# A change to a kernel

A Trainium2 kernel in raw Bass. Each change is traced through the code before it is run; then its result is given, and at the end why.

## The inputs

From the reference program:

~~~python
D_MODEL = 1024
BATCH = 1
SEQ = 512
DEPTH = 2
CHUNK = 64
D_FF = 2816
FFN_RES = 0.5
D_CONV = D_MODEL // 2
CONV_A_WIDTH = 31
N_HEADS_B = 8
HEAD_DIM = 64
D_ATTN = N_HEADS_B * HEAD_DIM
Q_BLOCK = 128
CONV_C_WIDTH = 3
D_SHORT = D_MODEL
N_EVEN = (DEPTH + 1) // 2
N_ODD = DEPTH // 2
D_IN_EVEN = 2 * D_CONV + 3 * D_ATTN + N_HEADS_B
D_IN_ODD = 3 * D_SHORT
EPS = 1e-6
kernel_name = "hybrid_conformer_fox_shortconv_trunk"
_drawn_inputs = setup_inputs
def setup_inputs(seed: int = 0) -> dict:
    key = jax.random.key(seed)
    ks = iter(jax.random.split(key, 32))
    f32 = jnp.float32
    def nrm(shape, fan_in):
        return jax.random.normal(next(ks), shape, f32) * (fan_in ** -0.5)
    def gain(shape):
        return 1.0 + 0.02 * jax.random.normal(next(ks), shape, f32)
    return {
        "x": jax.random.normal(next(ks), (BATCH, SEQ, D_MODEL), f32),
        "ffn1_norm": gain((DEPTH, D_MODEL)),
        "ffn1_w_gate": nrm((DEPTH, D_MODEL, D_FF), D_MODEL),
        "ffn1_w_up": nrm((DEPTH, D_MODEL, D_FF), D_MODEL),
        "ffn1_w_down": nrm((DEPTH, D_FF, D_MODEL), D_FF),
        "mix_norm": gain((DEPTH, D_MODEL)),
        "ffn2_norm": gain((DEPTH, D_MODEL)),
        "ffn2_w_gate": nrm((DEPTH, D_MODEL, D_FF), D_MODEL),
        "ffn2_w_up": nrm((DEPTH, D_MODEL, D_FF), D_MODEL),
        "ffn2_w_down": nrm((DEPTH, D_FF, D_MODEL), D_FF),
        "ev_w_in": nrm((N_EVEN, D_MODEL, D_IN_EVEN), D_MODEL),
        "ev_b_f": jax.random.uniform(next(ks), (N_EVEN, N_HEADS_B), f32, 1.0, 5.0),
        "ev_conv_w": nrm((N_EVEN, CONV_A_WIDTH, D_CONV), CONV_A_WIDTH),
        "ev_conv_b": 0.01 * jax.random.normal(next(ks), (N_EVEN, D_CONV), f32),
        "ev_conv_norm": gain((N_EVEN, D_CONV)),
        "ev_q_norm": gain((N_EVEN, HEAD_DIM)),
        "ev_k_norm": gain((N_EVEN, HEAD_DIM)),
        "ev_w_out": nrm((N_EVEN, D_CONV + D_ATTN, D_MODEL), D_CONV + D_ATTN),
        "od_w_in": nrm((N_ODD, D_MODEL, D_IN_ODD), D_MODEL),
        "od_conv_w": nrm((N_ODD, CONV_C_WIDTH, D_SHORT), CONV_C_WIDTH),
        "od_w_out": nrm((N_ODD, D_SHORT, D_MODEL), D_SHORT),
    }
def setup_inputs(seed=0):
    import zlib
    import numpy as np
    out = dict(_drawn_inputs(seed))
    spreads = {}
    factors = {'ffn1_norm': 3.495,
     'ffn2_norm': 4.824,
     'ev_conv_b': 5.274,
     'ev_conv_norm': 4.657,
     'ev_q_norm': 8.0,
     'ev_k_norm': 8.0}
    for name, (base, spread) in spreads.items():
        noise = np.random.default_rng([zlib.crc32(name.encode()), seed]).standard_normal(out[name].shape)
        drawn = base * np.exp(spread * noise) if base else spread * noise
        out[name] = __import__('jax').numpy.asarray(drawn.astype(out[name].dtype))
    for name, factor in factors.items():
        out[name] = (out[name] * factor).astype(out[name].dtype)
    return out
~~~

## The kernel

This version passes the check below. Parts that the changes do not touch are left out, as marked.

~~~python
import math
from contextlib import ExitStack
import concourse.bass as bass
from concourse import mybir
P = 128
BANKS = 8
EPS = 1e-6
MASKED = -1.0e30
class Phase:
    def __init__(self, kind, units, row_tiles, **more):
        self.kind, self.units, self.row_tiles = kind, units, row_tiles
        self.groups = units // 4
# ... lines 13 to 33 left out
def trunk(nc, t_in, out):
# ... lines 35 to 37 left out
    _, S, D = x_in.shape
    FF = t_in["ffn1_w_gate"].shape[2]
    CONV = t_in["ev_conv_w"].shape[2]
    TAPS = t_in["ev_conv_w"].shape[1]
    TAPS_C = t_in["od_conv_w"].shape[1]
    HEADS = t_in["ev_b_f"].shape[1]
    HD = t_in["ev_q_norm"].shape[1]
    ATT = HEADS * HD
    KD, KF, TB = D // P, FF // P, S // P
    CB, AB = CONV // P, ATT // P
    HALF = KF // 2
    QK = 2 * AB
# ... lines 50 to 83 left out
    ROW = 4 * S
# ... lines 85 to 88 left out
    H = room(2 * KF * ROW)
# ... lines 90 to 93 left out
    GATE, ACTED, SCALED, HID = room(2 * ROW), room(2 * ROW), room(ROW), room(ROW)
# ... lines 95 to 100 left out
    cum = own("cum", [HEADS, S])
    WIDE = 2 * P
# ... lines 103 to 127 left out
    VAT = H + 4 * AB * ROW
    v_hi, v_lo = at("v_hi", [P, TB, ATT], f32r, VAT), at("v_lo", [P, TB, ATT], f32r, VAT + TB * ATT * 4)
    wf_hi, wf_lo = at("wf_hi", [P, KD, P], f32r, VAT), at("wf_lo", [P, KD, P], f32r, VAT + KD * P * 4)
    CAT = VAT + 2 * TB * ATT * 4
    cat_hi, cat_lo = at("cat_hi", [P, KD, S], f32r, CAT), at("cat_lo", [P, KD, S], f32r, CAT + KD * ROW)
    conv = at("conv", [P, CB, S], f32, CAT)
    qk_raw = at("qk_raw", [P, QK, S], f32, CAT + KD * ROW)
    AIN = CAT + 2 * KD * ROW
    a_in = at("a_in", [P, CB, S], f32, AIN)
    assert AIN + CB * ROW <= H + 2 * KF * ROW
# ... lines 138 to 141 left out
    assert HID == SCALED + ROW
    NORM_AT = H + (AB + 2) * ROW
    h_rough, h_corr = at("h_rough", [2 * HEADS, S], f32, NORM_AT), at("h_corr", [2 * HEADS, S], f32, NORM_AT + ROW)
    h_mean, h_log = (at(name, [2 * HEADS, S], f32, H + (2 * AB + 2 + n) * ROW)
                      for n, name in enumerate(("h_mean", "h_log")))
    head_rstd = [at(f"head_rstd{n}", [2 * HEADS, S], f32, H + (4 * AB - 2 + n) * ROW)
                 for n in range(2)]
    head_fan = [at(f"head_fan{n}", [2 * HEADS, AB, P], f32, off) for n, off in enumerate((VAT + 2 * KD * P * 4, AIN))]
    qk_nrm = at("qk_nrm", [P, 2, S], f32, ACTED)
    lf = [at(f"lf{i}", [HEADS, S], f32, H + (AB + i) * ROW) for i in range(4)]
# ... lines 152 to 155 left out
    row_sel = at("row_sel", [P, HEADS, P], f32r, GATE)
    cum_r, ncum_r = at("cum_r", [P, S], f32r, SCALED), at("ncum_r", [P, S], f32r, HID)
    HALF_ROWS = [TB, TB // 2]
    PT = [XG + 2 * sum(HALF_ROWS) * WIDE * 4 * par for par in range(2)]
    pt_hi = [[at(f"pt_hi{par}{c}", [P, HALF_ROWS[c], WIDE], f32r, PT[par] + c * 2 * TB * WIDE * 4)
              for c in range(2)] for par in range(2)]
    pt_lo = [[at(f"pt_lo{par}{c}", [P, HALF_ROWS[c], WIDE], f32r,
                 PT[par] + c * 2 * TB * WIDE * 4 + HALF_ROWS[c] * WIDE * 4) for c in range(2)] for par in range(2)]
    NPR = 8
    PROBS_B = PT[1] + 2 * sum(HALF_ROWS) * WIDE * 4
    assert PROBS_B + NPR // 2 * ROW <= XG + 2 * KD * ROW
    probs_a, probs_b = (at(name, [P, NPR // 2, S], f32, off)
                        for name, off in (("probs_a", CAT + KD * ROW), ("probs_b", PROBS_B)))
    y_hi, y_lo = at("y_hi", [P, KD, S], f32r, H), at("y_lo", [P, KD, S], f32r, H + KD * ROW)
    c_in = at("c_in", [P, KD, S], f32, H + 2 * KD * ROW)
    c_out = at("c_out", [P, KD, S], f32, H + 3 * KD * ROW)
    fin = at("fin", [P, 2, S], f32, XG)
# ... lines 173 to 186 stand in the diff
    CHUNKS = PAIRS // 2
    INV_AT, TURN_AT, PT_AT, PV_AT, OUT_AT = 1, 2, 3, 5, 8
    STEPS = TB * (AB - 1) + OUT_AT + 2
    NEXT_SPLIT = (12, 14)
    def every(t, offset, period, count):
        n = (t - offset) // period
        return n if t >= offset and (t - offset) % period == 0 and n < count else None
    def tile_of(i):
# ... lines 195 to 201 stand in the diff
    SRC = {"h": (h_hi, h_lo), "y": (y_hi, y_lo)}
    def raws(ap):
        return ap.bitcast(f32)
    with ExitStack() as ctx:
        bank = [ctx.enter_context(nc.psum_tensor(f"bank{i}", [P, S], f32)) for i in range(BANKS)]
# ... lines 207 to 227 left out
        step = sem("step")
# ... lines 229 to 231 left out
        lf_abs, lf_exp, lf_log, cum_ready = (
            sem("lf_abs"), sem("lf_exp"), sem("lf_log"), sem("cum_ready"))
        cum_cleared, cumhi_ready, cumlo_ready = sem("cum_cleared"), sem("cumhi_ready"), sem("cumlo_ready")
        a_rstd, conv_moved, v_done = sem("a_rstd"), sem("conv_moved"), sem("v_done")
# ... lines 236 to 239 left out
        qk_mean, qk_root, qk_rstd, qk_fanned = sem("qk_mean"), sem("qk_root"), sem("qk_rstd"), sem("qk_fanned")
        qk_scaled, qkhi_ready, qklo_ready = sem("qk_scaled"), sem("qkhi_ready"), sem("qklo_ready")
        vhi_ready, vlo_ready = sem("vhi_ready"), sem("vlo_ready")
        scores_done, max_ready, exp_done = sem("scores_done"), sem("max_ready"), sem("exp_done")
        probs_turned, pthi_ready, ptlo_ready, pv_done = (
            sem("probs_turned"), sem("pthi_ready"), sem("ptlo_ready"), sem("pv_done"))
        ohi_ready, olo_ready = sem("ohi_ready"), sem("olo_ready")
        conv_done, a_sq, a_added, a_sum = sem("conv_done"), sem("a_sq"), sem("a_added"), sem("a_sum")
# ... lines 248 to 331 left out
        def _(pool):
# ... lines 333 to 344 left out
            pool.wait_ge(sel_ready, 1 + 2 * QK)
            pool.memset(raws(mask_r[:, :]), 0.0).then_inc(mask_cleared, 1)
# ... lines 347 to 361 left out
            def add_taps(n):
                for m in range(pool_taps[0], min(pool_taps[0] + n, TAPS * len(ACT_TILES))):
                    b, shift = ACT_TILES[m // TAPS], m % TAPS
                    if shift == 0:
                        continue
                    p = m - m // TAPS - 1
                    pool.wait_ge(tap_made, m + 1)
                    if p:
                        pool.wait_ge(tap_added, p)
                    pool.tensor_tensor(conv[:, b, shift:S], conv[:, b, shift:S], tap_prod[:, p % NPROD, 0:S - shift],
                                       ALU.add).then_inc(tap_added, 1)
                pool_taps[0] += n
            def gates(ph):
                pool.wait_ge(rstd_ready, ph.norm + 1)
                n = ph.units // 2
                def one(f, par):
# ... lines 378 to 384 left out
                    pool.tensor_tensor(scaled[:, :], src[:, par, :], rstd[:, :], ALU.mult).then_inc(gate_ready, 1)
# ... lines 386 to 396 left out
            for ph in phases:
                if ph.norm == 0 and ph.kind == "pair":
                    add_squares(0)
                if ph is A_GATE:
                    pool.wait_ge(unit_done, ph.unit0)
                    pool.memset(raws(wf_hi[:, :, :]), 0.0).then_inc(wf_cleared, 1)
                    pool.memset(raws(wf_lo[:, :, :]), 0.0).then_inc(wf_cleared, 1)
                if ph.kind == "pair":
                    gates(ph)
                if ph.kind == "single":
                    with pool.Fori(0, KD) as f:
                        pool.wait_ge(conv3_done, f + 1)
                        tile = c_out[:, bass.ds(f, 1), :]
                        pool.tensor_tensor(tile, tile, rstd[:, :].unsqueeze(1), ALU.mult).then_inc(y_gated, 1)
                if ph is A_GATE:
                    pool.wait_ge(pair_out, ph.pair0 + CB)
                    for n in range(2):
                        pool.memset(head_fan[n][:, :, :], 0.0).then_inc(fan_ready, 1)
                    pool.wait_ge(fan_ready, 2)
                    for n in range(2):
                        for half in range(2):
                            view = head_fan[n][:, half::2, :].rearrange("r j (a c) -> r j a c", a=2)
                            pool.affine_select(out=view, in_=view, compare_op=ALU.not_equal, fill=1.0,
                                               base=-2 * (half * AB + n * AB // 2),
                                               pattern=[[-2, AB // 2], [-1, 2], [0, HD]], channel_multiplier=1)\
# ... lines 422 to 425 left out
                    pool.memset(raws(row_sel[:, :, :]), 0.0).then_inc(rsel_step, 1)
                    for n, off in enumerate(range(0, P, 32)):
                        pool.wait_ge(rsel_step, n + 1)
                        done = rsel_ready if off == P - 32 else rsel_step
                        pool.affine_select(out=row_sel[:, :, :], in_=raws(row_sel[:, :, :]), compare_op=ALU.not_equal,
                                           fill=1.0, base=-off, pattern=[[-1, HEADS], [0, P]],
                                           channel_multiplier=1).then_inc(done, 1)
                    for n in range(QK):
                        add_taps(ACT_TAPS_QK[n])
                        if n == CUM_AT - 1:
                            pool.memset(raws(cum_r[:, :]), 0.0).then_inc(cum_cleared, 1)
                            pool.memset(raws(ncum_r[:, :]), 0.0).then_inc(cum_cleared, 1)
                if ph is VP:
                    add_taps(sum(ACT_TAPS_V))
                    pool.wait_ge(unit_done, ph.unit0 + ph.units)
                    for par in range(2):
                        for pt in (pt_hi[par], pt_lo[par]):
                            for c in range(2):
                                pool.memset(raws(pt[c][:, HALF_ROWS[c] - 1, 0:P]), 0.0).then_inc(pt_cleared, 1)
                    pool.wait_ge(ssq_done, 2)
                    for t in range(STEPS):
                        if 0 <= t - INV_AT < PAIRS:
                            pool.wait_ge(inv_ready, t - INV_AT + 1)
                            for i in (2 * (t - INV_AT), 2 * (t - INV_AT) + 1):
# ... lines 450 to 457 stand in the diff
                            if b > 1:
                                pool.wait_ge(a_added, b - 1)
                            first = sq[:, 0, :] if b == 1 else sq_sum[:, :]
                            pool.tensor_tensor(sq_sum[:, :], first, sq[:, b % 2, :], ALU.add).then_inc(a_added, 1)
                    pool.wait_ge(a_rstd, 1)
                    for b in range(CB):
                        pool.tensor_tensor(conv[:, b, :], conv[:, b, :], rstd[:, :], ALU.mult).then_inc(a_scaled, 1)
# ... lines 465 to 469 left out
        def _(act):
            act.dma_start(first_rows[:, :], t_in["ffn1_norm"].rearrange("l (k p) -> (l k) p", p=P))\
                .then_inc(first_arrived, 16)
            def split_hi(ph, g, u):
# ... lines 474 to 486 left out
                act.activation(w_hi[:, u % 2, 0:n], raw[:, u % 4, 0:n], ACT.Copy).then_inc(whi_ready, 1)
            def new_x(j, half, norm):
# ... lines 489 to 492 left out
                act.activation(xg_hi[:, one, :], x[:, one, :], ACT.Copy, scale=vec[:, bass.ds(j + GAIN_COL[norm], 1)])\
# ... lines 494 to 496 left out
            def norm_root(ready, n, mean, out_log, out_rough, done):
                logs[0] += 1
                act.wait_ge(ready, n)
                act.activation(out_log, mean, ACT.Ln).then_inc(log_ready, 1)
                act.wait_ge(log_ready, logs[0])
                act.activation(out_rough, out_log, ACT.Exp, scale=-0.5).then_inc(done, 1)
            def pair(ph):
                def group(g):
                    first = isinstance(g, int) and g == 0
                    for u in range(4):
# ... lines 507 to 511 left out
                        if ph is A_GATE and first and u == 3:
                            act.wait_ge(wf_arrived, 32)
                            act.wait_ge(wf_cleared, 2)
                            act.activation(wf_hi[:, :, 0:HEADS], wf_raw[:, :, :], ACT.Copy).then_inc(wfhi_ready, 1)
# ... lines 516 to 526 left out
                        if u % 2 == 1 and ph.gate == "silu":
                            act.wait_ge(pair_out, f + (ph.pair0 + 1))
                            act.activation(h_hi[:, bass.ds(f, 1), :], hid[:, :], ACT.Copy).then_inc(hhi_ready, 1)
# ... lines 530 to 563 left out
            def send(j, par):
# ... lines 565 to 572 left out
                act.activation(out_rows[:, par, :, :], bank[6 + par][:, :].rearrange("p (t c) -> p t c", t=TB),
                               ACT.Copy).then_inc(out_staged, 1)
# ... lines 575 to 578 left out
            def conv_taps(n):
                for m in range(act_taps[0], min(act_taps[0] + n, TAPS * len(ACT_TILES))):
                    b, shift = ACT_TILES[m // TAPS], m % TAPS
                    k = TAPS - 1 - shift
                    wk = conv_w[:, k * CB + b:k * CB + b + 1]
                    if shift == 0:
                        act.wait_ge(pair_out, A_GATE.pair0 + b + 1)
                        act.activation(conv[:, b, :], a_in[:, b, :], ACT.Identity, scale=wk,
                                       bias=vec[:, V_CB + b:V_CB + b + 1]).then_inc(tap_made, 1)
                        continue
                    p = m - m // TAPS - 1
                    if p >= NPROD:
                        act.wait_ge(tap_added, p - NPROD + 1)
                    act.activation(tap_prod[:, p % NPROD, 0:S - shift], a_in[:, b, 0:S - shift], ACT.Copy,
                                   scale=wk).then_inc(tap_made, 1)
                act_taps[0] += n
            def qk_high(n):
                t = HEAD_ORDER[n]
                dst = q_hi if t < AB else k_hi
                act.wait_ge(qk_scaled, n + 1)
                act.activation(dst[:, t % AB, :], qk_nrm[:, n % 2, :], ACT.Copy,
                               scale=qk_gain[:, t // AB:t // AB + 1]).then_inc(qkhi_ready, 1)
# ... lines 601 to 604 left out
            def conv_silu(b):
# ... lines 606 to 609 left out
                act.activation(cat_hi[:, b, :], a_act[b][:, :], ACT.Copy).then_inc(ahi_ready, 1)
            def attention(ph):
                for t in range(STEPS):
                    if t in NEXT_SPLIT:
                        split_hi(ph, 0, 4 + NEXT_SPLIT.index(t))
                    for par in range(2):
                        j = every(t, OUT_AT + par, TB, AB)
                        if j is not None:
                            p0 = par * HD
                            act.wait_ge(pv_done, 2 * (2 * j + 1) + par + 1)
                            act.activation(cat_hi[p0:p0 + HD, CB + j, :], bank[6 + par][p0:p0 + HD, :], ACT.Copy)\
                                .then_inc(ohi_ready, 1)
                    if 0 <= t - PT_AT < PAIRS:
                        for i in (2 * (t - PT_AT), 2 * (t - PT_AT) + 1):
                            qb, par, chunk = tile_of(i)[1], i % 2, i // 4
# ... lines 625 to 627 left out
                            c0 = qb % 2 * P
                            act.activation(pt_hi[par][chunk % 2][:, 0:qb + 1, c0:c0 + P],
                                           bank[4 + par][:, 0:(qb + 1) * P].rearrange("p (k q) -> p k q", q=P),
                                           ACT.Copy).then_inc(pthi_ready, 1)
                    if t < PAIRS:
                        for i in (2 * t, 2 * t + 1):
                            n = (tile_of(i)[1] + 1) * P
                            act.wait_ge(max_ready, i + 1)
                            if i >= NPR:
# ... lines 637 to 646 stand in the diff
                            act.wait_ge(conv_done, 1)
                            act.wait_ge(tap_added, (TAPS - 1) * n)
                        elif n == 2:
                            act.wait_ge(tap_added, (TAPS - 1) * 2)
# ... lines 651 to 657 stand in the diff
            act.wait_ge(first_ready, 1)
            new_x(0, 0, 0)
            split_hi(phases[0], 0, 0)
            new_x(1, 1, 0)
# ... lines 662 to 665 left out
            for ph in phases:
# ... lines 667 to 672 left out
                elif ph.kind == "single":
                    for i in range(ph.units):
                        split_hi(ph, i // 4, i % 4 + 2)
                        act.wait_ge(y_out, i + 1)
                        act.activation(y_hi[:, i, :], hid[:, :], ACT.Copy).then_inc(yhi_ready, 1)
                elif ph.kind == "qk":
                    act.wait_ge(vec_ready, 2)
                    act.activation(qk_gain[:, 0:1], vec[:, V_Q:V_Q + 1], ACT.Copy, scale=1.0 / math.sqrt(HD))\
# ... lines 681 to 696 stand in the diff
                            act.wait_ge(lf_exp, 1)
                            act.activation(lf[3][:, :], lf[2][:, :], ACT.Ln, bias=1.0).then_inc(lf_log, 1)
                        if i == CUM_AT:
                            act.wait_ge(cum_ready, 1)
                            act.wait_ge(cum_cleared, 2)
                            for r in range(0, P, HD):
# ... lines 703 to 722 stand in the diff
                            act.wait_ge(v_done, tb + 1)
                        else:
                            act.wait_ge(unit_done, ph.unit0 + ph.units)
                        act.activation(v_hi[:, tb, :], bank[tb][:, :], ACT.Copy, scale=rstd_col[:, tb:tb + 1])\
# ... lines 727 to 729 left out
        def _(dve):
            links = [0]
            def link(instruction):
                links[0] += 1
                instruction.then_inc(step, 1)
                dve.wait_ge(step, links[0])
# ... lines 736 to 742 left out
            def split_lo(ph, g, u):
# ... lines 744 to 749 left out
                dve.tensor_tensor(w_lo[:, u % 2, 0:n], raw[:, u % 4, 0:n], raws(w_hi[:, u % 2, 0:n]), ALU.subtract)\
                    .then_inc(wlo_ready, 1)
            def xg_low(j, norm):
                dve.wait_ge(xhi_ready, j + (KD * norm + 1))
                one = bass.ds(j, 1)
                dve.scalar_tensor_tensor(xg_lo[:, one, :], x[:, one, :], vec[:, bass.ds(j + GAIN_COL[norm], 1)],
                                         raws(xg_hi[:, one, :]), ALU.mult, ALU.subtract).then_inc(xlo_ready, 1)
            def invert(mean, rough_, corr_, out_):
                link(dve.tensor_tensor(corr_, rough_, rough_, ALU.mult))
                link(dve.scalar_tensor_tensor(corr_, corr_, -0.5, mean, ALU.mult, ALU.mult))
                return dve.scalar_tensor_tensor(out_, corr_, 1.5, rough_, ALU.add, ALU.mult)
            tap_order = [(b, n) for b in DVE_TILES for n in range(TAPS)]
            taps, tap_step = [0], {}
            def conv_taps(n, late=False):
                for b, shift in tap_order[taps[0]:taps[0] + n]:
                    k = TAPS - 1 - shift
                    wk = conv_w[:, k * CB + b:k * CB + b + 1]
                    src = a_in[:, b, :] if late else bank[7][:, :]
                    if shift == 0:
# ... lines 769 to 774 stand in the diff
                    else:
                        dve.wait_ge(step, tap_step[b])
                        op = dve.scalar_tensor_tensor(conv[:, b, shift:S], src[:, 0:S - shift], wk,
                                                      conv[:, b, shift:S], ALU.mult, ALU.add)
                    if k == 0:
                        op.then_inc(conv_done, 1)
                    else:
                        links[0] += 1
                        op.then_inc(step, 1)
                        tap_step[b] = links[0]
                taps[0] += n
            def pair(ph):
                def group(g):
                    first = isinstance(g, int) and g == 0
                    for u in range(4):
                        f, half = g * 2 + u // 2, u // 2
                        if ph is A_GATE and not first and u == 0:
                            dve.wait_ge(wfhi_ready, 1)
                            dve.tensor_tensor(wf_lo[:, :, 0:HEADS], wf_raw[:, :, :], raws(wf_hi[:, :, 0:HEADS]),
                                              ALU.subtract).then_inc(wflo_ready, 1)
# ... lines 795 to 798 left out
                        if first and u == 3 and ph is phases[0]:
                            dve.wait_ge(vec_turned, 2)
                            dve.tensor_copy(vec[:, FIRST:NVEC], bank[7][:, 0:NVEC - FIRST]).then_inc(vec_ready, 1)
                            dve.tensor_copy(conv_w[:, :], bank[7][:, P:P + TAPS * CB]).then_inc(vec_ready, 1)
                        if first and u == 0:
                            dve.wait_ge(ssq_done, ph.norm + 1)
                            dve.tensor_scalar(mean_sq[:, :], bank[6][:, :], 1.0 / D, EPS, ALU.mult, ALU.add)\
# ... lines 806 to 818 left out
                        if ph.gate == "silu":
                            dve.tensor_tensor(hid[:, :], bank[u][:, :], scaled[:, :], ALU.mult).then_inc(pair_out, 1)
                            dve.wait_ge(hhi_ready, f + (ph.h0 + 1))
                            one = bass.ds(f, 1)
                            dve.tensor_tensor(h_lo[:, one, :], hid[:, :].unsqueeze(1), raws(h_hi[:, one, :]),
                                              ALU.subtract).then_inc(hlo_ready, 1)
                        elif ph.gate == "sigmoid":
                            dst = bank[7][:, :] if f == DVE_TILES[0] else a_in[:, f, :]
                            dve.tensor_tensor(dst, bank[u][:, :], scaled[:, :], ALU.mult).then_inc(pair_out, 1)
# ... lines 828 to 846 left out
            def resid(ph):
                per_tile = 2 if ph.row_tiles == HALF else 1
                def group(g):
                    for u in range(4):
                        if u % per_tile == per_tile - 1:
# ... lines 852 to 855 left out
                            if ph is LAST:
                                if not isinstance(j, int) or j >= 2:
                                    dve.wait_ge(out_turned, j - 1)
                                dve.scalar_tensor_tensor(fin[:, half:half + 1, :], ps, ph.factor, x[:, one, :],
                                                         ALU.mult, ALU.add).then_inc(x_new, 1)
                            else:
                                dve.scalar_tensor_tensor(x[:, one, :], ps, ph.factor, x[:, one, :],
                                                         ALU.mult, ALU.add).then_inc(x_new, 1)
# ... lines 864 to 867 left out
            def merge(ph):
                for g in range(ph.groups):
                    for u in range(4):
                        if g >= 2:
                            tile = out_unit(g, u)[0]
                            dve.wait_ge(unit_done, ph.unit0 + 4 * g + u + 1)
                            dve.tensor_tensor(x[:, tile, :], bank[tile][:, :], x[:, tile, :], ALU.add)\
                                .then_inc(x_new, 1)
                        split_lo(ph, g, u + 2)
                        if (g, u) in SILU_AT:
                            b = SILU_AT.index((g, u))
                            dve.wait_ge(ahi_ready, b + 1)
                            dve.tensor_tensor(cat_lo[:, b, :], a_act[b][:, :], raws(cat_hi[:, b, :]), ALU.subtract)\
# ... lines 881 to 893 stand in the diff
            heads = slice(0, 2 * HEADS)
            def head_mean(n):
                dve.wait_ge(qk_sum, AB * n)
                dve.tensor_scalar(h_mean[:, :], bank[6][heads, :], 1.0 / HD, EPS, ALU.mult, ALU.add)\
                    .then_inc(qk_mean, 1)
            def head_invert(n):
                dve.wait_ge(qk_root, n)
                invert(h_mean[:, :], h_rough[:, :], h_corr[:, :], head_rstd[n - 1][:, :]).then_inc(qk_rstd, 1)
            def conv_norm(t):
                if t == A_SUM + 1:
# ... lines 904 to 931 stand in the diff
                                             raws(v_hi[:, tb, :]), ALU.mult, ALU.subtract).then_inc(vlo_ready, 1)
                for t in range(STEPS):
                    if 0 <= t - INV_AT < PAIRS:
# ... lines 935 to 940 stand in the diff
                            dve.wait_ge(scores_done, i + 1)
                            dve.tensor_reduce(neg_max[:, i:i + 1], bank[i % 4][:, 0:n], AX.X, ALU.max, negate=True)\
                                .then_inc(max_ready, 1)
                    for par in range(2):
                        j = every(t, OUT_AT + par, TB, AB)
                        if j is not None:
                            p0 = par * HD
# ... lines 948 to 964 stand in the diff
            dve.wait_ge(first_turned, 1)
            dve.tensor_copy(vec[:, 0:FIRST], bank[7][:, 0:FIRST]).then_inc(first_ready, 1)
            for j in range(KD + 1):
# ... lines 968 to 977 left out
            for ph in phases:
# ... lines 979 to 984 left out
                elif ph.kind == "single":
                    for i in range(ph.units):
# ... lines 987 to 991 left out
                        dve.tensor_tensor(hid[:, :], bank[i % 4][:, :], c_out[:, i, :], ALU.mult).then_inc(y_out, 1)
                        dve.wait_ge(yhi_ready, i + 1)
                        dve.tensor_tensor(y_lo[:, i, :], hid[:, :], raws(y_hi[:, i, :]), ALU.subtract)\
                            .then_inc(ylo_ready, 1)
                elif ph.kind == "qk":
                    dve.wait_ge(col_done, 1)
# ... lines 998 to 1012 stand in the diff
                        if i == 0:
                            dve.wait_ge(f_done, 1)
                            link(dve.tensor_tensor(lf[2][:, :], bank[5][0:HEADS, :], rstd[0:HEADS, :], ALU.mult))
# ... lines 1016 to 1024 stand in the diff
        def _(pe):
            def product(dst, a, b, start, stop):
                pe.matmul(dst, a[0], b[0], start=start, stop=False)
                pe.matmul(dst, a[0], b[1], start=False, stop=False)
                return pe.matmul(dst, a[1], b[0], start=False, stop=stop)
# ... lines 1030 to 1050 left out
            def pair(ph):
                def group(g):
                    first = isinstance(g, int) and g == 0
                    for u in range(4):
# ... lines 1055 to 1064 left out
                        if first and u == 1 and ph is phases[0]:
# ... lines 1066 to 1070 left out
                            pe.transpose(bank[7][:, P:P + TAPS * CB], conv_rows[:, :],
                                         ident[0:TAPS * CB, 0:TAPS * CB]).then_inc(vec_turned, 1)
# ... lines 1073 to 1147 left out
            def attention():
                def scores(t):
                    qb = Q_ORDER[t % TB]
                    n, j = max((qb + 1) * P, WIDE), t // TB
                    qs, c0 = slice(qb * P, (qb + 1) * P), max(qb - 1, 0) * P
                    m0 = (qb - c0 // P) * P
# ... lines 1154 to 1157 left out
                    if t % TB == 0:
                        pe.wait_ge(qklo_ready, 2 * (j + 1))
                    both = [(2 * j + par, slice(par * HD, (par + 1) * HD), bank[(2 * t + par) % 4]) for par in range(2)]
                    for h, rows, dst in both:
                        pe.matmul(dst[:, 0:n], q_hi[rows, j, qs], k_hi[rows, j, 0:n], start=True, stop=False)
                    for h, rows, dst in both:
                        pe.matmul(dst[:, 0:n], q_hi[rows, j, qs], k_lo[rows, j, 0:n], start=False, stop=False)
                    for h, rows, dst in both:
                        pe.matmul(dst[:, 0:n], q_lo[rows, j, qs], k_hi[rows, j, 0:n], start=False, stop=False)
                    for h, rows, dst in both:
                        pe.matmul(dst[:, 0:n], row_sel[rows, h, :], ncum_r[rows, 0:n], start=False, stop=False)
                    for h, rows, dst in both:
                        pe.matmul(dst[:, 0:n].rearrange("p (k c) -> p k c", c=P), cum_r[rows, qs],
                                  row_sel[rows, h:h + 1, :].broadcast_to([HD, n // P, P]), start=False, stop=False)
                    for h, rows, dst in both:
                        pe.matmul(dst[:, c0:c0 + WIDE], ident_r[:, :], mask_r[:, P - m0:P - m0 + WIDE],
# ... lines 1174 to 1180 stand in the diff
                            pe.wait_ge(ptlo_ready, i - 1)
                        n = tile_of(i)[1] + 1
                        for kb in range(n):
                            last = pe.transpose(bank[4 + i % 2][:, kb * P:(kb + 1) * P],
                                                probs(i, n * P)[:, kb * P:(kb + 1) * P], ident[:, :])
                        last.then_inc(probs_turned, 1)
                def weigh(chunk, par):
                    j, c = chunk // 2, chunk % 2
# ... lines 1189 to 1195 stand in the diff
                    dst = bank[6 + par][:, (1 - c) * WIDE:(2 - c) * WIDE]
                    for kb in range(HALF_ROWS[c]):
                        last = product(dst, (v_hi[:, kb, cols], v_lo[:, kb, cols]),
                                       (pt_hi[par][c][:, kb, :], pt_lo[par][c][:, kb, :]),
                                       kb == 0, kb == HALF_ROWS[c] - 1)
                    last.then_inc(pv_done, 1)
                for t in range(STEPS):
                    if t < PAIRS:
                        scores(t)
                    if t == A_SUM:
# ... lines 1206 to 1213 stand in the diff
                            weigh(chunk, par)
                    if 0 <= t - TURN_AT < PAIRS:
                        turn(t - TURN_AT)
# ... lines 1217 to 1220 left out
            def fan(n):
                if n == 0:
                    pe.wait_ge(fan_ready, 6)
                    pe.wait_ge(col_ready, 1)
                if n % AB == 0:
# ... lines 1226 to 1232 stand in the diff
                if n == AB:
                    pe.wait_ge(qk_mean, 1)
                pe.matmul(bank[6][0:2 * HEADS, :], head_sel[:, HEAD_ORDER[n], :], qk_sq_at[n % 4],
                          start=n % AB == 0, stop=n % AB == AB - 1).then_inc(qk_sum, 1)
# ... lines 1237 to 1239 left out
            for ph in phases:
# ... lines 1241 to 1253 left out
                elif ph.kind == "qk":
# ... lines 1255 to 1258 left out
                    pe.wait_ge(sel_ready, 2 + 2 * QK)
                    pe.wait_ge(identr_ready, 1)
                    for i in range(ph.units):
# ... lines 1262 to 1268 left out
                        if i == QK - 1:
                            fan(0)
                            fan(1)
                elif ph.kind == "v":
                    for u in range(ph.units):
                        pe.wait_ge(wlo_ready, ph.unit0 + u + 1)
                        wh, wl = weights(ph, u)
                        for tb in range(TB):
                            if u == 0:
                                pe.wait_ge(qk_out, QK - TB + tb + 1)
# ... lines 1279 to 1291 left out
                    pe.wait_ge(cumlo_ready, 2 * (P // HD))
# ... lines 1293 to 1297 left out
def kernel(**inputs):
# ... lines 1299 to 1303 left out
    for name in _INS:
        a = np.ascontiguousarray(inputs[name])
        arrays[f"in_{name}"] = a
        t_in[name] = nc.dram_tensor(f"in_{name}", a.shape, mybir.dt.from_np(a.dtype), kind="ExternalInput").ap()
# ... lines 1308 to 1310 left out
~~~

## The check

Each version is built for the chip and then run in the instruction-level simulator with its race detector on. The run must end, and the outputs must be finite and agree with the reference within bounds. A version can fail by a data race, a semaphore race, a deadlock, NaN or inf, wrong values, a read of memory that it has not written, or a refusal by the build. The simulator fills memory that was never written with NaN and refuses most reads of bytes that still belong to an earlier tile.

## Change 1, to the kernel above

~~~diff
--- before.py
+++ after.py
@@ -173,14 +173,15 @@
     out_rows = at("out_rows", [P, 2, TB, P], f32, XG + 2 * ROW)
     assert end[0] <= nc.sbuf_top, (end[0], nc.sbuf_top)
     DVE_TILES, ACT_TILES = [0, 2], [1, 3]
-    TAPS_A, TAPS_QK = [0, 4, 3, 4, 4, 4, 4, 4], [2, 2, 4, 2, 4, 1, 4, 4]
+    TAPS_A, TAPS_QK = [0, 4, 3, 4, 4, 4, 4, 4], [2, 2, 3, 2, 4, 1, 4, 1]
     assert sum(TAPS_A) + sum(TAPS_QK[:2]) == TAPS
-    TAPS_T = 1
-    ACT_TAPS_A, ACT_TAPS_QK, ACT_TAPS_V, ACT_TAPS_T = [3, 3, 4, 3], [2, 3, 4, 4, 4, 4, 4, 4], [4, 4, 4], 2
-    assert sum(ACT_TAPS_A) + sum(ACT_TAPS_QK) + sum(ACT_TAPS_V) + 4 * ACT_TAPS_T == TAPS * len(ACT_TILES)
+    TAPS_V, TAPS_T = [2, 2, 2], 1
+    ACT_TAPS_A, ACT_TAPS_QK, ACT_TAPS_V = [3, 3, 4, 3], [0, 4, 4, 4, 4, 4, 5, 5], [2, 3, 2, 3, 3, 2]
+    ACT_TAPS_T = {t: 1 for t in range(1, 5)}
+    assert sum(ACT_TAPS_A + ACT_TAPS_QK + ACT_TAPS_V) + sum(ACT_TAPS_T.values()) == TAPS * len(ACT_TILES)
     HEAD_ORDER = [half * AB + j for j in range(AB) for half in range(2)]
     CUM_AT = 6
-    V_FANS = [(1, 2), (2, 1), (3, 1)]
+    V_FANS = [(0, 2), (1, 0), (2, 0), (2, 2), (3, 0), (3, 1)]
     Q_ORDER = [TB - 1, TB - 2, 1, 0]
     TILES = HEADS * TB
     PAIRS = TILES // 2
@@ -195,7 +196,8 @@
         return 2 * (i // (2 * TB)) + i % 2, Q_ORDER[i // 2 % TB]
     def probs(i, n):
         return (probs_a, probs_b)[i // 4 % 2][:, i % 4, 0:n]
-    A_SQ, A_SUM = [4, 6, 8, 14], PAIRS
+    A_SQ, A_SUM = [4, 5, 7, 13], PAIRS
+    A_ROOT = A_SUM + 3
     assert sorted(Q_ORDER) == list(range(TB))
     MERGE_AT = (STEPS - 4, STEPS - 3)
     SILU_AT = [(0, 2), (0, 3), (1, 0), (1, 1)]
@@ -450,8 +452,7 @@
                                 n = (tile_of(i)[1] + 1) * P
                                 pool.tensor_scalar(probs(i, n), probs(i, n), row_inv[:, i:i + 1], None, ALU.mult)\
                                     .then_inc(probs_ready, 1)
-                        if t < 4:
-                            add_taps(ACT_TAPS_T)
+                        add_taps(ACT_TAPS_T.get(t, 0))
                         if t in A_SQ[1:]:
                             b = A_SQ.index(t)
                             pool.wait_ge(a_sq, b + 1)
@@ -637,10 +638,7 @@
                                 act.wait_ge(probs_turned, i - NPR + 1)
                             act.activation(probs(i, n), bank[i % 4][:, 0:n], ACT.Exp, bias=neg_max[:, i:i + 1],
                                            accum_out=row_sum[:, i:i + 1]).then_inc(exp_done, 1)
-                    if QK - 3 + t < QK:
-                        qk_high(QK - 3 + t)
-                    if t < 4:
-                        conv_taps(ACT_TAPS_T)
+                    conv_taps(ACT_TAPS_T.get(t, 0))
                     if t in A_SQ:
                         n = A_SQ.index(t)
                         if n < 2:
@@ -651,7 +649,7 @@
                         else:
                             act.wait_ge(conv_done, 2)
                         norm_squares((0, 1, 3, 2)[n], n)
-                    if t == A_SUM + 1:
+                    if t == A_ROOT:
                         norm_root(am_ready, 1, a_mean[:, :], a_log[:, :], a_rough[:, :], ar_ready)
             act.wait_ge(consts_ready, 3)
             act.activation(ident_r[:, :], ident[:, :], ACT.Copy).then_inc(identr_ready, 1)
@@ -681,16 +679,11 @@
                         .then_inc(qgain_ready, 1)
                     act.activation(qk_gain[:, 1:2], vec[:, V_Q + 1:V_Q + 2], ACT.Copy).then_inc(qgain_ready, 1)
                     for i in range(ph.units):
-                        if i == AB + 1:
-                            norm_root(qk_mean, 1, h_mean[:, :], h_log[:, :], h_rough[:, :], qk_root)
                         split_hi(ph, i // 4, i % 4 + 2)
                         act.wait_ge(qk_out, i + 1)
                         if i >= 4:
                             act.wait_ge(qk_sum, i - 3)
                         act.activation(qk_sq_at[i % 4], qk_raw[:, i, :], ACT.Square).then_inc(qk_sq, 1)
-                        if i == 1:
-                            act.wait_ge(conv_done, 1)
-                            act.activation(bank[7][:, :], a_in[:, DVE_TILES[1], :], ACT.Copy).then_inc(conv_moved, 1)
                         if i == 1:
                             act.wait_ge(lf_abs, 1)
                             act.activation(lf[2][:, :], lf[1][:, :], ACT.Exp, scale=-1.0).then_inc(lf_exp, 1)
@@ -703,20 +696,25 @@
                                 act.activation(cum_r[r:r + HEADS, :], cum[:, :], ACT.Copy).then_inc(cumhi_ready, 1)
                                 act.activation(ncum_r[r:r + HEADS, :], cum[:, :], ACT.Copy, scale=-1.0)\
                                     .then_inc(cumhi_ready, 1)
+                        if i == AB + 1:
+                            norm_root(qk_mean, 1, h_mean[:, :], h_log[:, :], h_rough[:, :], qk_root)
                         conv_taps(ACT_TAPS_QK[i])
                 elif ph.kind == "v":
-                    norm_root(qk_mean, 2, h_mean[:, :], h_log[:, :], h_rough[:, :], qk_root)
                     act.wait_ge(qgain_ready, 2)
                     qk_high(0)
+                    qk_high(1)
+                    conv_taps(ACT_TAPS_V[0])
+                    norm_root(qk_mean, 2, h_mean[:, :], h_log[:, :], h_rough[:, :], qk_root)
+                    qk_high(2)
                     split_hi(ph, 0, 2)
-                    conv_taps(ACT_TAPS_V[0])
-                    qk_high(1)
                     conv_taps(ACT_TAPS_V[1])
-                    qk_high(2)
+                    qk_high(3)
+                    conv_taps(ACT_TAPS_V[2])
                     split_hi(ph, 0, 3)
-                    conv_taps(ACT_TAPS_V[2])
-                    qk_high(3)
-                    qk_high(4)
+                    for n in range(AB, QK):
+                        qk_high(n)
+                        if n - AB < 3:
+                            conv_taps(ACT_TAPS_V[n - AB + 3])
                     act.wait_ge(col_ready, 1)
                     for tb in range(TB):
                         if tb < TB - 1:
@@ -769,6 +767,8 @@
                         if b == DVE_TILES[0]:
                             dve.wait_ge(pair_out, A_GATE.pair0 + b + 1)
                         else:
+                            dve.wait_ge(conv_done, 1)
+                            dve.tensor_copy(bank[7][:, :], a_in[:, b, :]).then_inc(conv_moved, 1)
                             dve.wait_ge(conv_moved, 1)
                         op = dve.tensor_scalar(conv[:, b, :], src, wk, vec[:, V_CB + b:V_CB + b + 1],
                                                ALU.mult, ALU.add)
@@ -881,13 +881,15 @@
                                 .then_inc(alo_ready, 1)
                         if g >= 2:
                             xg_low(tile, ph.next_norm)
+            def qk_scale(n):
+                dve.wait_ge(qk_fanned, n + 1)
+                if n >= 2:
+                    dve.wait_ge(qklo_ready, n - 1)
+                dve.tensor_tensor(qk_nrm[:, n % 2, :], qk_raw[:, n, :], bank[4 + n % 2][:, :], ALU.mult)\
+                    .then_inc(qk_scaled, 1)
             def qk_low(n):
                 t = HEAD_ORDER[n]
                 lo, hi = (q_lo, q_hi) if t < AB else (k_lo, k_hi)
-                dve.wait_ge(qk_fanned, n + 1)
-                fanned = bank[(4 if n < AB else 6) + n % 2]
-                dve.tensor_tensor(qk_nrm[:, n % 2, :], qk_raw[:, n, :], fanned[:, :], ALU.mult)\
-                    .then_inc(qk_scaled, 1)
                 dve.wait_ge(qkhi_ready, n + 1)
                 dve.scalar_tensor_tensor(lo[:, t % AB, :], qk_nrm[:, n % 2, :], qk_gain[:, t // AB:t // AB + 1],
                                          raws(hi[:, t % AB, :]), ALU.mult, ALU.subtract).then_inc(qklo_ready, 1)
@@ -904,28 +906,36 @@
                     dve.wait_ge(a_sum, 1)
                     dve.tensor_scalar(a_mean[:, :], bank[3][:, :], 1.0 / CONV, EPS, ALU.mult, ALU.add)\
                         .then_inc(am_ready, 1)
-                if t == A_SUM + 3:
+                if t == A_ROOT + 2:
                     dve.wait_ge(ar_ready, 1)
                     link(dve.tensor_tensor(a_corr[:, :], a_rough[:, :], a_rough[:, :], ALU.mult))
                     link(dve.scalar_tensor_tensor(a_corr[:, :], a_corr[:, :], -0.5, a_mean[:, :], ALU.mult, ALU.mult))
                     dve.scalar_tensor_tensor(rstd[:, :], a_corr[:, :], 1.5, a_rough[:, :], ALU.add, ALU.mult)\
                         .then_inc(a_rstd, 1)
             def attention(ph):
+                qk_scale(0)
+                qk_scale(1)
+                qk_low(0)
                 head_mean(2)
-                qk_low(0)
+                qk_scale(2)
+                qk_low(1)
+                conv_taps(TAPS_V[0])
                 split_lo(ph, 0, 2)
+                qk_scale(3)
+                qk_low(2)
                 head_invert(2)
-                qk_low(1)
-                qk_low(2)
                 qk_low(3)
-                dve.wait_ge(cumhi_ready, 2 * (P // HD))
-                for r in range(32, P, HD):
-                    dve.tensor_tensor(cum_r[r:r + HEADS, :], cum[:, :], raws(cum_r[0:HEADS, :]), ALU.subtract)\
-                        .then_inc(cumlo_ready, 1)
-                    dve.tensor_tensor(ncum_r[r:r + HEADS, :], raws(cum_r[0:HEADS, :]), cum[:, :], ALU.subtract)\
-                        .then_inc(cumlo_ready, 1)
+                conv_taps(TAPS_V[1])
                 split_lo(ph, 0, 3)
-                qk_low(AB)
+                qk_scale(4)
+                conv_taps(TAPS_V[2])
+                qk_scale(5)
+                qk_low(4)
+                qk_scale(6)
+                qk_low(5)
+                qk_scale(7)
+                qk_low(6)
+                qk_low(7)
                 for tb in range(TB):
                     dve.wait_ge(vhi_ready, tb + 1)
                     dve.scalar_tensor_tensor(v_lo[:, tb, :], bank[tb][:, :], rstd_col[:, tb:tb + 1],
@@ -935,6 +945,14 @@
                         cols = slice(2 * (t - INV_AT), 2 * (t - INV_AT) + 2)
                         dve.wait_ge(exp_done, 2 * (t - INV_AT) + 2)
                         dve.reciprocal(row_inv[:, cols], row_sum[:, cols]).then_inc(inv_ready, 1)
+                    if 0 <= t - PT_AT < PAIRS:
+                        for i in (2 * (t - PT_AT), 2 * (t - PT_AT) + 1):
+                            qb, par, c = tile_of(i)[1], i % 2, i // 4 % 2
+                            dve.wait_ge(pthi_ready, i + 1)
+                            dst = (slice(None), slice(0, qb + 1), slice(qb % 2 * P, (qb % 2 + 1) * P))
+                            dve.tensor_tensor(pt_lo[par][c][dst],
+                                              bank[4 + par][:, 0:(qb + 1) * P].rearrange("p (k q) -> p k q", q=P),
+                                              raws(pt_hi[par][c][dst]), ALU.subtract).then_inc(ptlo_ready, 1)
                     if t < PAIRS:
                         for i in (2 * t, 2 * t + 1):
                             n = (tile_of(i)[1] + 1) * P
@@ -948,17 +966,7 @@
                             dve.wait_ge(ohi_ready, 2 * j + par + 1)
                             dve.tensor_tensor(cat_lo[p0:p0 + HD, CB + j, :], bank[6 + par][p0:p0 + HD, :],
                                               raws(cat_hi[p0:p0 + HD, CB + j, :]), ALU.subtract).then_inc(olo_ready, 1)
-                    if 0 <= t - PT_AT < PAIRS:
-                        for i in (2 * (t - PT_AT), 2 * (t - PT_AT) + 1):
-                            qb, par, c = tile_of(i)[1], i % 2, i // 4 % 2
-                            dve.wait_ge(pthi_ready, i + 1)
-                            dst = (slice(None), slice(0, qb + 1), slice(qb % 2 * P, (qb % 2 + 1) * P))
-                            dve.tensor_tensor(pt_lo[par][c][dst],
-                                              bank[4 + par][:, 0:(qb + 1) * P].rearrange("p (k q) -> p k q", q=P),
-                                              raws(pt_hi[par][c][dst]), ALU.subtract).then_inc(ptlo_ready, 1)
-                    if QK - 3 + t < QK:
-                        qk_low(QK - 3 + t)
-                    conv_taps(TAPS_T, late=True)
+                    conv_taps(TAPS_T, late=t >= PT_AT + 1)
                     conv_norm(t)
                     if t in NEXT_SPLIT:
                         split_lo(ph, 0, 4 + NEXT_SPLIT.index(t))
@@ -998,15 +1006,6 @@
                     dve.tensor_copy(rstd_col[:, :].unsqueeze(2),
                                     bank[4][:, :].rearrange("p (t c) -> p t c", t=TB)[:, :, 0:1]).then_inc(col_ready, 1)
                     for i in range(ph.units):
-                        if i == AB + 1:
-                            head_mean(1)
-                        if i == 3:
-                            dve.wait_ge(lf_log, 1)
-                            link(dve.scalar_tensor_tensor(lf[1][:, :], lf[0][:, :], 0.0, lf[3][:, :], ALU.min,
-                                                          ALU.subtract))
-                            link(dve.memset(lf[2][:, :], 1.0))
-                            dve.tensor_tensor_scan(cum[:, :], lf[2][:, :], lf[1][:, :], 0.0, ALU.mult, ALU.add)\
-                                .then_inc(cum_ready, 1)
                         dve.wait_ge(unit_done, ph.unit0 + i + 1)
                         dve.tensor_tensor(qk_raw[:, i, :], bank[i % 4][:, :], rstd[:, :], ALU.mult).then_inc(qk_out, 1)
                         split_lo(ph, i // 4, i % 4 + 2)
@@ -1016,9 +1015,25 @@
                             link(dve.tensor_scalar(lf[0][:, :], lf[2][:, :], b_f[:, 0:1], None, ALU.add))
                             dve.scalar_tensor_tensor(lf[1][:, :], lf[0][:, :], -1.0, lf[0][:, :], ALU.mult, ALU.max)\
                                 .then_inc(lf_abs, 1)
+                        if i == 3:
+                            dve.wait_ge(lf_log, 1)
+                            link(dve.scalar_tensor_tensor(lf[1][:, :], lf[0][:, :], 0.0, lf[3][:, :], ALU.min,
+                                                          ALU.subtract))
+                            link(dve.memset(lf[2][:, :], 1.0))
+                            dve.tensor_tensor_scan(cum[:, :], lf[2][:, :], lf[1][:, :], 0.0, ALU.mult, ALU.add)\
+                                .then_inc(cum_ready, 1)
                         if i == AB + 1:
+                            head_mean(1)
+                        if i == QK - 1:
+                            dve.wait_ge(cumhi_ready, 2 * (P // HD))
+                            for r in range(32, P, HD):
+                                dve.tensor_tensor(cum_r[r:r + HEADS, :], cum[:, :], raws(cum_r[0:HEADS, :]),
+                                                  ALU.subtract).then_inc(cumlo_ready, 1)
+                                dve.tensor_tensor(ncum_r[r:r + HEADS, :], raws(cum_r[0:HEADS, :]), cum[:, :],
+                                                  ALU.subtract).then_inc(cumlo_ready, 1)
+                        conv_taps(TAPS_QK[i])
+                        if i == AB + 2:
                             head_invert(1)
-                        conv_taps(TAPS_QK[i])
                 elif ph.kind == "v":
                     attention(ph)
         @block.tensor
@@ -1174,7 +1189,7 @@
                                   start=False, stop=True).then_inc(scores_done, 1)
                 def turn(t):
                     if t == 0:
-                        pe.wait_ge(qk_scaled, AB)
+                        pe.wait_ge(qk_scaled, QK)
                     for i in (2 * t, 2 * t + 1):
                         pe.wait_ge(probs_ready, i + 1)
                         if i >= 2:
@@ -1189,7 +1204,6 @@
                     pe.wait_ge(ptlo_ready, 4 * chunk + 4)
                     if chunk == 0:
                         pe.wait_ge(pt_cleared, 8)
-                        pe.wait_ge(qk_scaled, QK)
                     if c == 0 and j:
                         pe.wait_ge(olo_ready, 2 * (j - 1) + par + 1)
                     cols = slice(j * P, (j + 1) * P)
@@ -1206,8 +1220,6 @@
                         pe.wait_ge(exp_done, 2 * t)
                         pe.wait_ge(a_added, CB - 1)
                         pe.matmul(bank[3][:, :], ones[:, :], sq_sum[:, :], start=True, stop=True).then_inc(a_sum, 1)
-                    if QK - 3 + t < QK:
-                        fan(QK - 3 + t)
                     for par in range(2):
                         chunk = every(t, PV_AT + par, 2, CHUNKS)
                         if chunk is not None:
@@ -1226,7 +1238,7 @@
                     pe.wait_ge(qk_rstd, n // AB + 1)
                 if n >= 2:
                     pe.wait_ge(qk_scaled, n - 1)
-                pe.matmul(bank[(4 if n < AB else 6) + n % 2][:, :], head_fan[n // AB][:, n % AB, :], head_rstd[n // AB][:, :],
+                pe.matmul(bank[4 + n % 2][:, :], head_fan[n // AB][:, n % AB, :], head_rstd[n // AB][:, :],
                           start=True, stop=True).then_inc(qk_fanned, 1)
             def head_sum(n):
                 pe.wait_ge(qk_sq, n + 1)
~~~

### Trace

1. Hunks in order.
 - Constants: `TAPS_QK`, new `TAPS_V`, `ACT_TAPS_QK/V/T`, six entries in `V_FANS`.
 - `A_SQ` becomes [4,5,7,13]; `A_ROOT` = 19.
 - Pool and ACT take attention taps from a dictionary over t = 1..4.
 - ACT drops `qk_high(QK-3+t)`; the conv root moves to `A_ROOT`.
 - ACT, qk units: the bank 7 copy is removed and `norm_root` goes after the square. ACT, v: all eight `qk_high` run there.
 - DVE: the bank 7 copy arrives in `conv_taps`; `qk_scale` is split from `qk_low`; `pt_lo` moves ahead of the max; taps read bank 7 until t = 3; `cumlo`, `lf`, `head_mean(1)` and `head_invert(1)` move.
 - PE: `turn` waits for `qk_scaled` 8, `weigh` loses that wait, and every fan uses bank 4 or 5.

2. Tap counts. DVE: 27 + 4 = 31 finishes tile 0. The rest of `TAPS_QK` gives 3+2+4+1+4+1 = 15, `TAPS_V` gives 6, and ten remain for t = 0..9, so `conv_done` reaches 2 at t = 9. ACT wants it at t = 13. ACT: 13 + 30 + 15 + 4 = 62, and the assertion holds. Pool uses the same lists: `add_taps(sum(ACT_TAPS_V))` is 15, then one at each of t = 1..4. `tap_added` therefore reaches 60 at Pool's t = 4, ahead of ACT's need at t = 7.

3. Does the DVE copy into bank 7 overtake anything? `dve.wait_ge(conv_done, 1)` follows the last tap of tile 0, so bank 7's old contents have been read. `a_in[:, 2, :]` was written by an earlier DVE instruction, and the `conv_done` of a later one has been waited on. The tap then waits `conv_moved` 1, so the same-engine read-after-write that the Trainium skill's Vector engine page warns of has its semaphore. The write is fp32 into PSUM from VectorE, a legal form. The ACT producer of `conv_moved` is gone, leaving one producer.

4. How long is bank 7 read? `late=t >= PT_AT + 1` is false for t = 0..3. Fans no longer touch banks 6 and 7. The first PE write to bank 7 is `weigh(0, 1)` at t = 6, behind `ptlo_ready` 4. Increments 3 and 4 come from DVE t = 4, where the `pt_lo` block precedes that step's tap; the t = 3 tap precedes both on the in-order queue. The last bank 7 read is therefore finished. From t = 4 the source is `a_in` tile 2, which `head_fan[1]` (2,048 bytes at `AIN`, tile 0 only) does not cover.

5. The two-slot `qk_nrm`. DVE order is scale 0, scale 1, low 0, mean 2, scale 2, low 1, scale 3, low 2, invert 2, low 3, scale 4, scale 5, low 4, scale 6, low 5, scale 7, low 6, low 7. `qk_scale(n)` waits `qklo_ready` n-1: for n = 2, 1 from low 0; for n = 3, 2 from low 1; for n = 5, 4 from low 3; for n = 7, 6 from low 5. All are issued earlier, so no self-wait. Each `qk_low(n-2)` had waited `qkhi_ready` n-1, so ACT's read of the slot is over too.

6. Fans on banks 4 and 5. `fan(n)` waits `qk_scaled` n-1, the reader of n-2 in the same bank. Fan 0 also waits `col_ready`, which covers the old bank 4. `lf[2]`'s read of bank 5 precedes `qk_rstd` 1 on DVE. `turn(0)` waits `qk_scaled` 8, so the last fans have been consumed; `weigh` is behind the turns through `ptlo_ready`.

7. Can the v phase lock? Two fans in qk plus six entries make eight. Fan 2 at (0,2) needs scale 0, fan 3 at (1,0) needs scale 1; neither needs unit 2. Unit 2's low weights need DVE past low 1, hence scale 2 from fan 2, and ACT's `split_hi(ph, 0, 2)` after high 2. `head_mean(2)` needs `qk_sum` 8; the lines placing the last `head_sum` calls are left out, but in the passing code `head_mean(2)` already preceded that split. Fan 4 at (2,0) needs `qk_rstd` 2: invert 2 follows low 2 and ACT's root, whose `qk_mean` 2 comes early. Unit 3 needs `split_lo(ph, 0, 3)`, after low 3. Fan 6 needs scaled 5 (scale 4, from fan 4), fan 7 needs scaled 6 (scale 5, from fan 5). The chain advances.

8. Aliases in H. `lf[2]` and `h_rough` share row 6, `lf[3]` and `h_corr` row 7. The scan at i = 3 precedes `head_mean(1)` at i = 5 on DVE, and ACT writes `h_rough` only after `qk_mean` 1. The q/k placement lines are left out. If they are four consecutive AB-row blocks, rows 6, 7, 10, 11, 14 and 15 are tiles 2 and 3, reached only from n = 4 on in `HEAD_ORDER`; low 4 follows invert 2, high 5 waits scaled 6 after invert 2, low 5 follows scale 5 (fans 0..3 ended), and low 7 follows scale 7 (all fans ended). `probs_a` over `qk_raw` starts after a max, which follows low 7.

9. The qk units. Could `head_mean(1)` after unit 5 lock with `head_sum(4)`, which waits `qk_mean` 1? Only if PE issues `head_sum(4)` before unit 5's product; lines 1262 to 1268 are left out. ACT's `qk_sum` i-3 over four square slots suits a lagged sum, though it does not prove one. `fan(0)` at i = 7 needs invert 1 at DVE i = 6: no cycle. `cumlo` at i = 7 needs `cumhi_ready` 4 from ACT i = 6, whose `cum_cleared` needs Pool taps made through ACT i = 5. `cum` is its own buffer, and the input operands start in quadrant 0.

10. `pt_lo` before the max. At t = 3 DVE waits `pthi_ready` 1 and 2; ACT issues these before its t = 3 exponential, from `turn(0)` at PE t = 2, which needs Pool t = 1 and DVE's inverse at t = 1. No dependence on the t = 3 max. At t = 8, `pt_lo` of tiles 10 and 11 needs ACT step 8 and PE turn at step 7. At t = 18, the last, tiles 30 and 31 come from `turn(15)` at PE t = 17. `weigh(2, 0)` at t = 9 needs `olo_ready` 1 from DVE t = 8.

11. Conv norm. Pool's adds at t = 5, 7 and 13 match ACT's squares, giving `a_added` 3 before the sum at t = 16. The mean is at DVE t = 17, the root at ACT t = 19, `rstd` at t = 21; `STEPS` is 22, so t = 21 runs. Pool waits `a_rstd` after its loop. Placement of `sq` and `a_rough` is left out.

12. Weighing: no printed line yields a fault. The unseen `head_sum` position is the remaining doubt. The riskiest new access is the bank 7 read through t = 3, closed by `pe.wait_ge(ptlo_ready, 4 * chunk + 4)`. The forecast is that the version passes.

Verdict before the run: it passes the check (chance of passing: 82 in 100).

### Result

The version passed the check. It also gave the right result on a Trainium2 chip.

## Why change 1 passed

A near version failed with a data race:

~~~text
RaceCondition: Single-core race (core 0)
WRITE(bank7) without proper synchronization with prior op READ(bank7) which is DVE instruction #227, but this WRITE is only synchronized with DVE instructions through #226.
[cut]
~~~

From that version to this one:

~~~diff
--- before.py
+++ after.py
@@ -768,4 +768,5 @@
                             dve.wait_ge(pair_out, A_GATE.pair0 + b + 1)
                         else:
+                            dve.wait_ge(conv_done, 1)
                             dve.tensor_copy(bank[7][:, :], a_in[:, b, :]).then_inc(conv_moved, 1)
                             dve.wait_ge(conv_moved, 1)
@@ -883,4 +884,6 @@
             def qk_scale(n):
                 dve.wait_ge(qk_fanned, n + 1)
+                if n >= 2:
+                    dve.wait_ge(qklo_ready, n - 1)
                 dve.tensor_tensor(qk_nrm[:, n % 2, :], qk_raw[:, n, :], bank[4 + n % 2][:, :], ALU.mult)\
                     .then_inc(qk_scaled, 1)
~~~

The easiest place to break is the second use of bank 7. `dve.tensor_copy(bank[7][:, :], a_in[:, b, :])` overwrites the bank that the taps of tile 0 read. Only `dve.wait_ge(conv_done, 1)` just above it orders it after the last of those taps, since a `k == 0` tap increments `conv_done` and not `step`.

The near version lacked that wait and raced on a bank 7 write against a bank 7 read, DVE instruction #227. It also lacked the `qklo_ready` wait in `qk_scale`, but that wait guards the two slots of `qk_nrm` and not bank 7, so the message does not speak of it. The message names no writer. Likely #227 is the thirty-first tap of tile 0, #226 the thirtieth, already waited on through `dve.wait_ge(step, tap_step[b])`, and the write is the copy.

On that reading the message gives the deciding rule: being later on the DVE queue does not order a write after an earlier DVE read. The Trainium skill's Vector engine page measures the same need for a semaphore only for read-after-write; whether the near version would harm a chip was not run. Before the change the copy stood on ACT behind `act.wait_ge(conv_done, 1)`, so the wait had to move with it.

The copy's own result is covered by `dve.wait_ge(conv_moved, 1)`. PE's next write of bank 7, `weigh(0, 1)`, waits for `ptlo_ready` 4, whose last increments come at DVE t = 4, after the t = 3 tap.

The trace in hindsight. Step 3 decided it: it asked whether the moved copy could overtake the old readers of bank 7 and closed on `dve.wait_ge(conv_done, 1)`, the one of the near version's two missing waits that concerns bank 7; step 5 traced the other, `qklo_ready`. Step 4 closed the end of that bank's life; its link from the t = 3 tap to `ptlo_ready` rests on DVE queue order.

Recounted: 27 + 4 = 31 and 15 + 6 + 10 = 31 DVE taps, 13 + 30 + 15 + 4 = 62 ACT taps, `STEPS` 22.

Steps 7, 8 and 9 rested on left-out lines: the use of `V_FANS`, the q/k placement and the place of `head_sum(4)`. The pass settles that none of these deadlocks or corrupts data in this version.

To carry over. When a copy moves to the engine that also reads the copy's destination, check that a semaphore from the last such reader is waited on before the copy; the queue's order did not satisfy the checker here.
